# A change to a kernel

A Trainium2 kernel in raw Bass. Each change is traced through the code before it is run; then its result is given, and at the end why.

## The inputs

From the reference program:

~~~python
D_MODEL = 1024
BATCH = 1
SEQ = 256
DEPTH = 1
GRID_W = 64
CTX_LEN = 256
MLA_HEADS = 8
MLA_Q_RANK = 256
MLA_KV_RANK = 256
MLA_NOPE = 64
MLA_ROPE = 32
MLA_V = 64
MLA_SCALE = (MLA_NOPE + MLA_ROPE) ** -0.5
Q_BLOCK = 128
RET_HEADS = 4
RET_DK = 128
RET_DV = 128
RET_CHUNK = 128
D_FF = 2816
CONV_WIDTH = 3
ROPE_BASE = 10000.0
EPS = 1e-6
MLA_WIDTH = MLA_HEADS * MLA_V
RET_WIDTH = RET_HEADS * RET_DV
MIX_WIDTH = MLA_WIDTH + RET_WIDTH
IN_SIZES = (MLA_Q_RANK, MLA_KV_RANK, MLA_ROPE, RET_HEADS * RET_DK, RET_HEADS * RET_DK, RET_WIDTH, RET_WIDTH)
IN_SPLITS = tuple(int(v) for v in np.cumsum(IN_SIZES)[:-1])
IN_COLS = int(sum(IN_SIZES))
CHUNK = 64
D_MIX = D_MODEL
SWA_HEAD_DIM = 64
SWA_HEADS = (D_MIX // 2) // SWA_HEAD_DIM
SWA_KV_HEADS = 2
SWA_WIDTH = SWA_HEADS * SWA_HEAD_DIM
SWA_KV_WIDTH = SWA_KV_HEADS * SWA_HEAD_DIM
WINDOW = 128
WINDOW_CHUNKS = WINDOW // CHUNK
HGRN_HEAD_DIM = 128
HGRN_WIDTH = D_MIX - SWA_WIDTH
D_IN = sum(IN_SIZES_2)
MEM_LEN = 256
def setup_inputs(seed=0):
    out = dict(first_inputs(seed))
    for name, value in second_inputs(seed + 1).items():
        if name != "x":
            out[name + "_2"] = value
    return out
def setup_inputs(seed=0):
    import zlib
    import numpy as np
    out = dict(_drawn_inputs(seed))
    spreads = {}
    factors = {'g_norm1': 7.161,
     'g_q': 8.0,
     'g_kv': 8.0,
     'g_ret': 8.0,
     'g_norm2': 6.408,
     'conv_b': 6.005,
     'sinks_2': 64.0,
     'hgrn_lb_2': 5.966}
    for name, (base, spread) in spreads.items():
        noise = np.random.default_rng([zlib.crc32(name.encode()), seed]).standard_normal(out[name].shape)
        drawn = base * np.exp(spread * noise) if base else spread * noise
        out[name] = __import__('jax').numpy.asarray(drawn.astype(out[name].dtype))
    for name, factor in factors.items():
        out[name] = (out[name] * factor).astype(out[name].dtype)
    return out
~~~

## The kernel

This version passes the check below. Parts that the changes do not touch are left out, as marked.

~~~python
import math
from contextlib import ExitStack
import concourse.bass as bass
import numpy as np
from concourse import mybir
F32 = mybir.dt.float32
F32R = mybir.dt.float32r
U32 = mybir.dt.uint32
ALU = mybir.AluOpType
ACT = mybir.ActivationFunctionType
AX_X = mybir.AxisListType.X
P = 128
# ... lines 13 to 33 left out
UNIT = 1024
NRAW = 6
NSPLIT = 3
# ... lines 37 to 39 left out
C_RCOS = C_ONES + 128
# ... lines 41 to 53 left out
def constants():
# ... lines 55 to 69 left out
    full = np.concatenate([r, r, q, q], axis=1)
    c[:, C_MCOS:C_MSIN] = np.cos(full).reshape(T, P, ROPE).transpose(1, 0, 2).reshape(P, -1)
    c[:, C_MSIN:C_WEXP] = np.sin(full).reshape(T, P, ROPE).transpose(1, 0, 2).reshape(P, -1)
# ... lines 73 to 86 left out
        at = C_SWA + t * P
# ... lines 88 to 92 left out
VEC = {}
# ... lines 94 to 104 left out
        _at += _n
SUMMED = (4, 5, 6, 7, 8, 9, 10, 11)
# ... lines 107 to 117 stand in the diff
    out = []
    def add(name, kind, matrix, c0, cols, kt=KD, nk=2):
        out.append((name, kind, kt, nk, cols, [(0, cols, matrix, c0)]))
    def ada(ps):
        for p in ps:
            add(f"ada{p}", "sum" if p in SUMMED else "direct", a["w_ada"], 512 * p, 512)
    ada((0, 2, 1, 3))
    add("cq", "rows", a["w_in"], 0, 256, nk=4)
    add("rq", "rows", a["w_in"], 544, 512)
    add("ckvpe", "rows", a["w_in"], 256, 256 + ROPE)
    add("rk", "rows", a["w_in"], 544 + 512, 512)
    add("rv", "rows", a["w_in"], 544 + 1024, 512)
    add("rg", "rows", a["w_in"], 544 + 1536, 512)
# ... lines 131 to 134 left out
    ada(SUMMED)
    for p in range(2):
        add(f"wout{p}", "rows", a["w_out"], 512 * p, 512)
    add("wk0", "cols", a["wk_x_2"], 0, 512)
    for p in range(NFF):
        w = a["w_up"]
        out.append((f"up{p}", "cols", KD, 2, 512, [(0, 256, w, 256 * p), (256, 256, w, FF + 256 * p)]))
# ... lines 142 to 144 left out
    add("wk1", "cols", a["wk_x_2"], 512, 512)
    add("fh", "cols", w, 1280, 512)
    add("qa", "cols", w, 0, 512)
    add("qh", "cols", w, 768, 512)
    add("kva", "kva", w, 512, 256, nk=4)
# ... lines 150 to 155 left out
    for p in range(2):
        add(f"wq{p}", "cols", a["wq_x_2"], 512 * p, 512)
# ... lines 158 to 165 left out
NORMS = [("x1", D, 1), ("ctx", D, 1), ("cq", 256, 1), ("ckv", 256, 1), ("ckvc", 256, 1), ("mem", D, 1),
         ("x2", D, 2), ("final", D, 4), ("mixpost", D, 2), ("xpre", D, 1), ("xpost", D, 2), ("ffnpre", D, 1),
         ("ffnpost", D, 2)]
WIDTH = {name: w for name, w, _ in NORMS}
PARTS = {name: n for name, _, n in NORMS}
SUMS_BEFORE, _sums = {}, 0
for _name, _, _n in NORMS:
    SUMS_BEFORE[_name] = _sums
    _sums += T * _n
POWS = ["x1", "ctx", "cq", "ckv", "ckvc", "mem", "ret", "x2", "final", "hgrn",
        "mixpost0", "mixpost1", "xpre", "xpost0", "xpost1", "ffnpre", "ffnpost0", "ffnpost1"]
POW = {name: n for n, name in enumerate(POWS)}
SLOT_NAMES = [name for name in POWS if name[-1] != "1" or name == "x1"]
SLOT = {name: n for n, name in enumerate(SLOT_NAMES)}
POW_COLS = {**{f"{name}{t}": 1 for name in ("mixpost", "xpost", "ffnpost") for t in range(T)}, "ret": 8, "hgrn": 8, "final": 4}
ROUNDS = ([("mla", t, h) for t in range(T) for h in range(MLA_H)]
# ... lines 182 to 186 left out
UNSCALED = ("xpre", "ffnpre")
SHIFTED = ("x1", "ctx", "x2")
SHARED = ("x1", "ctx")
GAIN_OF = {"mem": "g_mem_2", "cq": "g_q", "ckv": "g_kv", "ckvc": "g_kv", "mix": "g_mix_pre_2",
           "xpre": "g_x_pre_2", "ffnpre": "g_ffn_pre_2"}
MLA_PANELS = (6, 7, 8, 9)
FILLERS = {"mla": tuple(f"ada{p}" for p in MLA_PANELS), "swa": ("ih", "gh", "wv0"), "x": ()}
# ... lines 194 to 201 left out
def copied_by_dve(kind, n):
    return kind != "mla" and n % 2 == 1
# ... lines 204 to 210 stand in the diff
    per = 2 if kind == "x" else 8
    return (kind, t, h // per), h % per, h % per == per - 1
def build(nc, a, const, out):
    panels = plan_panels(a)
    units, units_of, summed, direct = [], {name: [] for name, *_ in panels}, [], []
    def add_unit(name, k0, nk, cols, sources, kind):
        units_of[name].append(len(units))
        units.append((name, k0, nk, cols, sources))
        summed.append(kind == "sum")
        direct.append(kind == "direct")
    sums = [(name, k0, nk, cols, sources, kind) for p in SUMMED for name, kind, kt, nk, cols, sources in panels
            if name == f"ada{p}" for k0 in range(0, kt, nk)]
    for name, kind, kt, nk, cols, sources in panels:
        if kind == "sum":
            continue
        for n, k0 in enumerate(LATE_FIRST.get(name, range(0, kt, nk))):
            for other, m in EARLIER.get((name, n), ()):
                _, kind_, _, nk_, cols_, sources_ = next(x for x in panels if x[0] == other)
                add_unit(other, m * nk_, nk_, cols_, sources_, kind_)
            if any((name, n) in early for early in EARLIER.values()):
                continue
            add_unit(name, k0, nk, cols, sources, kind)
            for _ in range(SUMS_BESIDE.get((name, n), 0)):
                add_unit(*sums.pop(0))
    assert not sums
    last_unit = {name: us[-1] for name, us in units_of.items()}
    first_unit = {name: us[0] for name, us in units_of.items()}
    split_units = [u for u in range(len(units)) if not summed[u] and not direct[u]]
    split_of = {u: n for n, u in enumerate(split_units)}
    ends = set(last_unit.values())
# ... lines 241 to 250 stand in the diff
    with ExitStack() as ctx:
        base = (nc.sbuf_base + 63) // 64 * 64
        at = [base]
        top = [0]
        def sb(name, shape, dt=F32):
            nbytes = (int(np.prod(shape[1:])) * 4 + 31) // 32 * 32
            t = nc.alloc_sbuf_tensor_at(name, shape, dt, offset=at[0])
            at[0] += nbytes
            top[0] = max(top[0], at[0])
            return t
        w_hi = [sb(f"w_hi{i}", [P, UNIT], F32R) for i in range(NSPLIT)]
        w_lo = [sb(f"w_lo{i}", [P, UNIT], F32R) for i in range(NSPLIT)]
# ... lines 263 to 268 stand in the diff
        c_parts_at = at[0]
        c_cols = sb("c_cols", [P, KD, 32])
        at[0] = c_parts_at
# ... lines 272 to 285 left out
        hcT_lo = sb("hcT_lo", [P, KD, TOK], F32R)
        after_hc = at[0]
        vrow = [sb(f"vrow{g}", [P, P]) for g in range(len(VEC_GROUPS))]
        in_ctx = sb("in_ctx", [P, T, D])
        at[0] = shared
        ckvT_hi = sb("ckvT_hi", [P, 2, 2 * TOK], F32R)
        ckvT_lo = sb("ckvT_lo", [P, 2, 2 * TOK], F32R)
        xi_f = sb("xi_f", [P, RH, TOK])
        assert at[0] <= after_hc
# ... lines 295 to 300 stand in the diff
        after_rows = at[0]
        at[0] = after_hc
# ... lines 303 to 306 left out
        at[0] = after_rows
# ... lines 308 to 312 left out
        at[0] = decay_at
        kT1 = sb("kT1", [P, MLA_H // 2, 2 * TOK])
        assert at[0] <= after_ret
        at[0] = after_ret
# ... lines 317 to 320 left out
        at[0] = h_at
# ... lines 322 to 324 left out
        at[0] = h_at
        kT0 = sb("kT0", [P, MLA_H // 2, 2 * TOK])
        kT = (kT0, kT1)
        at[0] = epoch + 4 * (C_END - C_E1 + 3 * D)
# ... lines 329 to 335 left out
        at[0] = epoch
# ... lines 337 to 359 left out
        at[0] = qs_at
        sxqT = sb("sxqT", [P, KD, TOK])
        at[0] = qs_at
        mix_row = sb("mix_row", [P, T, D])
        at[0] = end
# ... lines 365 to 367 left out
        at[0] = top[0]
# ... lines 369 to 374 stand in the diff
        cqT_hi = sb("cqT_hi", [P, 2, TOK], F32R)
        cqT_lo = sb("cqT_lo", [P, 2, TOK], F32R)
        at[0] = fbuf_at
        fbuf = sb("fbuf", [P, 2, 2, TOK])
        k0 = sb("k0", [P, C_RCOS])
        ident = k0[:, C_ID:C_ID + P]
        sel_col = k0[:, C_SEL:C_SEL + 4]
        ones = k0[:, C_ONES:C_ONES + P]
        vcol = [sb(f"vcol{g}", [P, sum(n for _, n in vs)]) for g, vs in enumerate(VEC_GROUPS)]
# ... lines 384 to 404 left out
        at[0] = prob_at
        rstate = sb("rstate", [P, 2, 512])
# ... lines 407 to 417 stand in the diff
        filled = [sem(f"filled{i}") for i in range(8)]
# ... lines 419 to 423 left out
        in_conv = sem("in_conv")
# ... lines 425 to 429 left out
        in_ctxx = sem("in_ctxx")
# ... lines 431 to 495 left out
        def multiplied(eng, i):
            group, _, last = group_of(ROUNDS[i])
# ... lines 498 to 511 left out
        def unit_view(t, u):
            _, _, nk, cols, _ = units[u]
            return t[:, 0:nk * cols]
# ... lines 515 to 587 left out
        def _(pe):
# ... lines 589 to 608 left out
            def halves_of_unit(u, nk):
                slot = split_of[u] % NSPLIT
                return (unit_view(w_hi[slot], u).rearrange("p (k n) -> p k n", k=nk),
                        unit_view(w_lo[slot], u).rearrange("p (k n) -> p k n", k=nk))
            def keep_busy(o, n):
                for _ in range(n):
                    pe.transpose(o, ident, ident)
            def panel(name, outs, step, before=None):
                _, kind, kt, nk, cols, _ = next(x for x in panels if x[0] == name)
# ... lines 618 to 697 left out
            def turn(name, wait_src=None, pairs=None, banks=None):
                src = turn_src(name)
                kt = next(x[1] for x in TURNS if x[0] == name)
                if name in UNSCALED:
                    pass
                elif wait_src is None:
                    rows_scaled(pe, name)
                else:
                    wait_src()
                if name in UNSCALED:
                    ps_ = list(pairs or range(kt // 2))
                    for p in ps_:
                        claim(("turn", name, p), banks[p % len(banks)] if banks else next_small())
                    for t in range(T):
                        if t:
                            keep_busy(ps(("turn", name, ps_[0]))[:, P:2 * P], BUSY.get(name, 0))
                        for p in ps_:
                            pe.wait_ge(res_ready, RES[BEFORE[name]] - 2 * T + 2 * t + p // 2 + 1)
                            o = ps(("turn", name, p))
                            for kk in range(2):
                                c = (kk * T + t) * P
                                ins = pe.transpose(o[:, c:c + P], src(t, 2 * p + kk), ident)
                            if t == T - 1:
                                fill(ins, ("turn", name, p))
                    return
                for p in pairs or range(kt // 2):
                    use = ("turn", name, p)
                    o = claim(use, banks[p % len(banks)] if banks else next_small())
                    for kk in range(2):
                        for t in range(T):
                            c = (kk * T + t) * P
                            ins = pe.transpose(o[:, c:c + P], src(t, 2 * p + kk), ident)
                    fill(ins, use)
            def turn_before(name):
                done = set()
                def before(k):
                    if k // 2 not in done:
                        done.add(k // 2)
# ... lines 736 to 738 left out
            def turn_vectors(g, b=None):
                n = vcol[g].shape[1]
                o = claim(("vec", g), next_small() if b is None else b)
# ... lines 742 to 745 left out
                else:
                    pe.wait_ge(in_conv, 16 * 4)
                fill(pe.transpose(o[:, 0:n], vrow[g][0:n, :], ident[0:n, 0:n]), ("vec", g))
# ... lines 749 to 756 stand in the diff
                        ins = pe.matmul(ps(use)[j:j + 32, 0:TOK], c_cols[:, k0 + kk, :],
                                        w[:, kk, half * TOK:(half + 1) * TOK],
                                        start=u == first_unit[name], stop=u == last_unit[name])
                if u == last_unit[name]:
                    fill(ins, use)
                else:
                    ins.then_inc(direct_used, 1)
            def sum_spread(p, b=None):
                use = ("spread", p)
                o = claim(use, next_small() if b is None else b)
                m = sum_of(p)
                pe.wait_ge(unit_ready, by_dve[last_unit[f"ada{p}"]])
# ... lines 769 to 774 left out
            def ada_spread(p, b):
                use = ("spread", p)
                o = claim(use, b)
                emptied(pe, (f"ada{p}", 0))
                for off in range(2):
                    ins = pe.matmul(o[:, 4 * off:4 * off + 4], ada_row(p)[:, off * P:(off + 1) * P], sel_col,
                                    start=True, stop=True)
                fill(ins, use)
            turn_vectors(0, 4)
            for p, b in ((0, 0), (2, 1), (1, 6), (3, 7)):
                claim((f"ada{p}", 0), b)
            idle = ps(("ada3", 0))[:, 0:P]
            keep_busy(idle, BUSY["start"])
            pe.wait_ge(csilu_ready, 3)
            for u in units_of["ada0"]:
                direct_unit(u)
                keep_busy(idle, BUSY["ada"])
            turn_vectors(1, 2)
            pe.wait_ge(in_sel, 16)
            ada_spread(0, 3)
# ... lines 795 to 819 stand in the diff
            ada_spread(3, 6)
            turn("x1", None, range(2, 3), (7,))
            next(rg)
            turn("x1", None, range(3, 4), (6,))
            next(rq)
            next(rg)
            run(cq)
            run(rg)
# ... lines 828 to 834 stand in the diff
            run(ckvpe)
            rk = rows_steps("rk", hT_hi, hT_lo, None, cT, b=0)
            for _ in range(3):
                next(rk)
            turn("mem")
            run(rk)
            rv = rows_steps("rv", hT_hi, hT_lo, None, cT, b=4)
            for _ in range(3):
                next(rv)
            turn("cq", None, None, (0,))
            run(rv)
            rows_panel("uq0", cqT_hi, cqT_lo, turn_before("cq"))
            turn("ckv", None, None, (2,))
            turn("ckvc", None, None, (3,))
            for what, src in (("rk", rk_row), ("rq", rq_row)):
                for t in range(T):
                    use = ("rT", what, t)
                    o = claim(use, next_small())
                    pe.wait_ge(ret_row_ready, 2 * (what == "rk") + t + 1)
# ... lines 854 to 856 left out
            for d, kd in enumerate((rkf, rkb)):
                use = ("rstate", d)
                o = claim(use, next_small())
                for t in range(T):
                    emptied(pe, ("rk", T + t))
                    emptied(pe, ("rv", T + t))
# ... lines 863 to 867 left out
            for what in ("rk", "rq"):
# ... lines 869 to 877 left out
            rows_panel("uq1", cqT_hi, cqT_lo)
# ... lines 879 to 930 left out
            def attend(kind, work=()):
                rounds = [r for r in ROUNDS if r[0] == kind]
                start = ROUND[rounds[0]]
                def score(r):
                    i = ROUND[r]
                    _, t, h = r
# ... lines 937 to 969 left out
                def times_values(r):
                    i = ROUND[r]
                    _, t, h = r
                    group, at_, last = group_of(r)
# ... lines 974 to 978 left out
                    nk = key_tiles(kind, t)
# ... lines 980 to 1011 left out
            def mixed(kind, sem_):
                for t in range(T):
                    emptied(pe, ("o", kind, t, 0))
                if sem_ is not None:
# ... lines 1016 to 1184 left out
            for _ in range(LEAD["swa"]):
# ... lines 1186 to 1230 left out
            gated_rows("ffnpre")
        @block.sync
# ... lines 1233 to 1241 stand in the diff
                        ready(sp, (units[v][0], 0))
                    else:
                        sp.wait_ge(direct_used, inner_direct[v])
                dst = unit_view(raw[slot], u).rearrange("p (k n) -> p k n", k=nk)
# ... lines 1246 to 1252 stand in the diff
                            sp.dma_start(vrow[g][r:r + n, :], vec_src[name]).then_inc(done, 16)
                for t in range(T):
                    if u == (1, 3)[t]:
                        sp.dma_start(res[:, t, :], a["x"][t * P:(t + 1) * P, :]).then_inc(in_x[t], 16)
                if u == units_of["rg"][2]:
                    sp.dma_start(in_ctx[:, :, :], a["ctx"].rearrange("(t p) d -> p t d", p=P)).then_inc(in_ctxx, 16)
                if u == last_unit["qa"]:
# ... lines 1260 to 1266 stand in the diff
                    sp.wait_ge(gate_zero, 1)
                    sp.dma_start(gate[0:1, 0, :], a["b_ada"][2 * D:3 * D].partition_broadcast(1)).then_inc(in_gate, 16)
# ... lines 1269 to 1275 left out
        def _(pool):
# ... lines 1277 to 1280 left out
            for n, name in enumerate(POWS):
                r, c = (SLOT[name], 0) if name in SLOT else (SLOT[name[:-1] + "0"], 1)
                w = c + POW_COLS.get(name, T)
# ... lines 1284 to 1286 left out
        def _(act):
# ... lines 1288 to 1293 left out
            fed = [0]
            def feed(name, held=0):
                feed_units(reach(last_unit[name] + 1 if name else 0, held))
            def feed_units(stop):
                while fed[0] < min(stop, len(units)):
                    u = fed[0]
                    fed[0] += 1
# ... lines 1301 to 1310 stand in the diff
                while summed[n] or direct[n]:
                    n += 1
                feed_units(n + 1 if stop is None else min(n + 1, stop))
            for name, _ in VEC_GROUPS[0]:
                g, r, n = VEC[name]
                act.dma_start(vrow[g][r:r + n, :], vec_src[name]).then_inc(in_c, 16)
            act.dma_start(k0[:, C_SEL:C_RCOS], const[:, C_SEL:C_RCOS]).then_inc(in_sel, 16)
# ... lines 1318 to 1329 left out
            def turn(name, after=None, pairs=None):
                kt = next(x[1] for x in TURNS if x[0] == name)
                hi, _, c = turn_dst(name)
                limit = reach(last_unit[after] + 1, 1) if after else 0
                if name in GAIN_OF:
                    emptied(act, ("vec", VEC[GAIN_OF[name]][0]))
                for p in pairs or range(kt // 2):
                    if p != 1:
                        feed_one(limit)
                    use = ("turn", name, p)
                    dst = hi[:, 2 * p:2 * p + 2, c:c + TOK]
                    if name in SHIFTED:
                        emptied(act, use)
                        act.activation(dst, fbuf[:, p % 2, :, :], ACT.Copy).then_inc(turn_hi, 1)
                        continue
                    ready(act, use)
                    if name in GAIN_OF:
                        act.activation(hi[:, 2 * p, c:c + TOK], ps(use)[:, 0:TOK], ACT.Copy,
                                       scale=vec(GAIN_OF[name], 2 * p))
                        act.activation(hi[:, 2 * p + 1, c:c + TOK], ps(use)[:, TOK:2 * TOK], ACT.Copy,
                                       scale=vec(GAIN_OF[name], 2 * p + 1)).then_inc(turn_hi, 1)
                    else:
                        act.activation(dst, ps(use)[:, :].rearrange("p (k t) -> p k t", k=2),
                                       ACT.Copy).then_inc(turn_hi, 1)
            def full(name, p):
                use = ("turn", name, p)
                ready(act, use)
                act.wait_ge(acol_ready, ACOLS[name, p // 2])
                before = turn_lo_at[name, p] - 2
                if before > 0:
                    act.wait_ge(turn_lo, before)
                for kk in range(2):
                    gain, shift = gain_shift(name, 2 * p + kk)
                    ins = act.activation(fbuf[:, p % 2, kk, :], ps(use)[:, kk * TOK:(kk + 1) * TOK], ACT.Identity,
                                         scale=gain, bias=shift)
                free(ins, use)
# ... lines 1366 to 1371 left out
            for i, name in enumerate(("c", "c_ctx")):
                _, c, n = VEC[name]
                act.activation(c_cols[:, :, i], ps(use)[:, c:c + n], ACT.Silu).then_inc(csilu_ready, 1)
            _, c, n = VEC["c"]
# ... lines 1376 to 1383 left out
            for name, _ in VEC_GROUPS[1]:
                g, r, n = VEC[name]
                act.dma_start(vrow[g][r:r + n, :], vec_src[name]).then_inc(in_vec, 16)
            def ada(p):
                use = (f"ada{p}", 0)
                ready(act, use)
                free(act.activation(ada_row(p), ps(use)[:, 0:TOK], ACT.Copy), use)
            for t in range(T):
                act.wait_ge(in_x[t], 16)
                square("x1", 0, t, res[:, t, :])
                if t == 0:
# ... lines 1395 to 1409 stand in the diff
            full("x1", 3)
            turn("x1", None, range(3, 4))
            feed_units(last_unit["cq"] + 1)
# ... lines 1413 to 1415 left out
            feed_units(last_unit["rg"] + 1)
            scale_row("ctx", in_ctx[:, 1, :], in_ctx[:, 1, :])
            feed_units(last_unit["rq"] + 1)
            for t in range(T):
# ... lines 1420 to 1432 stand in the diff
            act.dma_start(row[:, :, :], a["mem_2"].rearrange("(t p) d -> p t d", p=P)).then_inc(in_mem, 16)
            feed("rq")
            for t in range(T):
                emptied(act, ("cq", t))
                square("cq", 0, t, cq_row[:, t, :])
            feed("ckvpe")
            for t in range(2 * T):
                use = ("ckvpe", t)
# ... lines 1441 to 1443 left out
            for t in range(2 * T):
                emptied(act, ("ckvpe", t))
# ... lines 1446 to 1449 left out
            feed_units(last_unit["rk"] + 1)
# ... lines 1451 to 1464 left out
            feed("rk", 1)
            for h in range(RH):
# ... lines 1467 to 1474 stand in the diff
                dst = rv_row if t < T else rvc_row
# ... lines 1476 to 1478 left out
            for t in range(T):
                use = ("rT", "rq", t)
# ... lines 1481 to 1484 left out
            for p in range(2):
                feed_units(min(reach(last_unit[f"uq{p}"] + 1), last_unit["ukv1"] + 1))
# ... lines 1487 to 1491 left out
            def copy_gate(p):
                use = ("spread", p)
# ... lines 1494 to 1497 left out
            for p in range(2):
                feed_units(last_unit["ukv1"] + 1)
# ... lines 1500 to 1521 left out
            def attend(kind, events={}):
# ... lines 1523 to 1525 left out
                base_unit = first_unit[FILLERS[kind][0]] if kind == "swa" else None
                def exponentials(r):
                    i = ROUND[r]
                    _, t, h = r
                    n = key_tiles(kind, t) * P
                    src = fbuf[:, i % 2, 0, 0:n] if kind == "swa" else ps(("score",) + r)[:, 0:n]
# ... lines 1532 to 1704 left out
            feed_units(last_unit["wv1"] + 1)
            turn("xpre", "wv1")
            feed("wv1")
            square_res("xpre", "mixpost")
            copy_row("wv1", Vx[:, :, 512:])
            for p in range(2):
                feed(f"wq{p}", p)
# ... lines 1712 to 1722 left out
            turn("ffnpre")
            feed_units(first_unit["gu0"] + NSPLIT)
            square_res("ffnpre", "xpost")
# ... lines 1726 to 1730 left out
            act.wait_ge(rstd_ready, POW["ffnpre"] + 1)
            for p in range(NFF):
                feed_units(last_unit[f"gu{p}"] + 1)
                if p:
                    round_product(p - 1)
                feed(f"gu{p}", 1)
                for t in range(T):
# ... lines 1738 to 1740 left out
                    act.activation(sg[:, p % 2, t, :], ps((f"gu{p}", t))[:, 0:TOK], ACT.Silu,
                                   scale=rstd[:, SLOT["ffnpre"], t:t + 1]).then_inc(sg_ready, 1)
                feed(f"gu{p}")
# ... lines 1744 to 1750 left out
        def _(dve):
# ... lines 1752 to 1757 left out
            fed = [0]
            def feed(name, held=0):
                feed_units(reach(last_unit[name] + 1 if name else 0, held))
            def accumulate(u, ks=None):
# ... lines 1762 to 1770 stand in the diff
                    elif chunk in GATES:
                        for p in SUM_AFTER.get(chunk, ()):
                            ready(dve, ("spread", p))
                        dve.wait_ge(in_gate, 32)
                        ins = dve.scalar_tensor_tensor(acc, w, csilu[:, 0, 0:1], gate_of(chunk), ALU.mult, ALU.add)
                    else:
                        for p in SUM_AFTER.get(chunk, ()):
                            ready(dve, ("spread", p))
                        ins = dve.tensor_scalar(acc, w, csilu[:, 0, 0:1], None, ALU.mult)
                    if k < k0 + nk - 1:
# ... lines 1781 to 1783 left out
            def feed_units(stop):
                while fed[0] < min(stop, len(units)):
                    u = fed[0]
                    fed[0] += 1
                    if direct[u]:
                        continue
                    if summed[u]:
                        if units[u][1]:
                            dve.wait_ge(unit_ready, by_dve[u] - 1)
                        k0, nk = units[u][1:3]
                        accumulate(u, range(k0 + 1, k0 + nk) if units[u - 1][0].startswith("down") else None)
                        continue
                    if units[u][0].startswith("down") and u + 1 < len(units) and summed[u + 1]:
                        if units[u + 1][1]:
                            dve.wait_ge(unit_ready, by_dve[u] - 1)
# ... lines 1799 to 1805 stand in the diff
                n = SLOT[name]
# ... lines 1807 to 1828 left out
            def turn(name, after=None, pairs=None, events={}):
                kt = next(x[1] for x in TURNS if x[0] == name)
                hi, lo, c = turn_dst(name)
                scaled = name in SHIFTED
                limit = reach(last_unit[after] + 1, 1) if after else 0
                def full(p):
                    use = ("turn", name, p)
                    ready(dve, use)
                    before = turn_lo_at[name, p] - 2 if p >= 2 else turn_lo_at[name, 0] - 1
                    if before:
                        dve.wait_ge(turn_lo, before)
                    if name in SHARED:
                        dve.wait_ge(acol_ready, ACOLS[name, p // 2])
                    for kk in range(2):
                        gain, shift = gain_shift(name, 2 * p + kk)
                        src = ps(use)[:, kk * TOK:(kk + 1) * TOK]
                        ins = dve.tensor_scalar(fbuf[:, p % 2, kk, :], src, gain, shift, ALU.mult, ALU.add)
                    free(ins, use)
                def rest(p):
                    use = ("turn", name, p)
                    h, l = hi[:, 2 * p:2 * p + 2, c:c + TOK], lo[:, 2 * p:2 * p + 2, c:c + TOK]
                    dve.wait_ge(turn_hi, turn_hi_at[name, p])
                    if scaled:
                        dve.tensor_tensor(l, fbuf[:, p % 2, :, :], h.bitcast(F32), ALU.subtract).then_inc(turn_lo, 1)
                    elif name in GAIN_OF:
                        for kk in range(2):
                            ins = dve.scalar_tensor_tensor(l[:, kk, :], ps(use)[:, kk * TOK:(kk + 1) * TOK],
                                                           vec(GAIN_OF[name], 2 * p + kk), h[:, kk, :].bitcast(F32),
                                                           ALU.mult, ALU.subtract)
                        free(ins, use)
                    else:
                        free(dve.tensor_tensor(l, ps(use)[:, :].rearrange("p (k t) -> p k t", k=2), h.bitcast(F32),
                                               ALU.subtract), use)
                chosen = list(pairs or range(kt // 2))
                feed_units(min(fed[0] + 1, limit))
                if scaled:
                    full(chosen[0])
                for p in chosen:
                    if scaled and p + 1 in chosen and not full_by_act(name, p + 1):
                        full(p + 1)
                    if p in events:
                        events[p]()
                    rest(p)
                    if p in (1, 2):
                        feed_units(min(fed[0] + 1, limit))
# ... lines 1874 to 1877 left out
            def spread(p):
                use = ("spread", p)
# ... lines 1880 to 1898 left out
            variance("x1")
            columns(1)
            scale_rows("x1", [res[:, 0, :]], [row[:, 0, :]])
            emptied(dve, ("vec", 1))
# ... lines 1903 to 1910 stand in the diff
            gain_column(0, modc[:, 8:16], "g_norm1", [("spread", 1), ("spread", 3)], slice(KD // 2, KD))
            turn("x1", None, range(2, 4), {3: lambda: feed_units(units_of["rg"][2] + 1)})
            gain_column(2, modx[:, 8:16], "g_norm1", [])
            feed_units(last_unit["cq"] + 1)
            variance("ctx")
# ... lines 1916 to 1923 stand in the diff
                return dve.tensor_tensor(dst1, a1, b0, ALU.add)
# ... lines 1925 to 1946 left out
            feed("rq")
            dve.wait_ge(in_k1, 16)
            for t in range(T):
                rope_ret(("rq", t), t, rq_row)
# ... lines 1951 to 1958 left out
            feed("ckvpe")
            for name in ("cq", "ckv", "ckvc"):
                variance(name)
# ... lines 1962 to 1967 stand in the diff
            step(dve.tensor_tensor(lbc[:, 3, :], lbc[:, 1, :], lbc[:, 2, :], ALU.add))
# ... lines 1969 to 1998 left out
            for t in range(T):
# ... lines 2000 to 2011 stand in the diff
                ready(dve, use)
                for d, dst in enumerate((rkf, rkb)):
                    for h in range(RH):
# ... lines 2015 to 2023 stand in the diff
                free(dve.tensor_copy(rkT[:, :, t * P:(t + 1) * P], ps(use)[:, :].rearrange("p (h t) -> p h t", h=RH)), use)
# ... lines 2025 to 2036 left out
            feed_units(min(reach(last_unit["uq0"] + 1), last_unit["ukv1"] + 1))
            dve.wait_ge(xi_ready, 2 * RH)
            for t in range(T):
                emptied(dve, ("rT", "rq", t))
            for d in range(2):
                dve.tensor_tensor(xi[d][:, :, :], xi[d][:, :, :], rqT[:, :, :], ALU.mult).then_inc(qx_ready, 1)
            feed_units(last_unit["ukv1"] + 1)
# ... lines 2044 to 2049 left out
            for t in range(T):
                emptied(dve, ("rg", t))
                step(dve.tensor_tensor(sgate[:, t, :], sgate[:, t, :], g_ret[:, :], ALU.mult))
            def more_sums(n):
                feed_units(fed[0] + n)
            for t in range(2 * T):
                emptied(dve, ("ckvpe", t))
# ... lines 2057 to 2102 left out
            def attend(kind, events={}):
# ... lines 2104 to 2106 left out
                def maxima(r):
                    i = ROUND[r]
                    _, t, h = r
# ... lines 2110 to 2155 left out
            def divide(r):
                kind, t, _ = r
                group, n, _ = group_of(r)
# ... lines 2159 to 2411 left out
            dve.wait_ge(rstd_ready, POW["ffnpre"] + 1)
# ... lines 2413 to 2426 left out
                    free(dve.scalar_tensor_tensor(prod_row(p, t), ps(use)[:, TOK:], rstd[:, SLOT["ffnpre"], t:t + 1],
                                                  sg[:, p % 2, t, :], ALU.mult, ALU.mult), use)
# ... lines 2429 to 2449 left out
~~~

## The check

Each version is built for the chip and then run in the instruction-level simulator with its race detector on. The run must end, and the outputs must be finite and agree with the reference within bounds. A version can fail by a data race, a semaphore race, a deadlock, NaN or inf, wrong values, a read of memory that it has not written, or a refusal by the build. The simulator fills memory that was never written with NaN and refuses most reads of bytes that still belong to an earlier tile.

## Change 1, to the kernel above

~~~diff
--- before.py
+++ after.py
@@ -107,11 +107,10 @@
 GATES = (4, 5, 10, 11)
 SUM_AFTER = {8: (4, 5), 10: (6, 7)}
 SUMS_BESIDE = {**{(name, n): 1 for name in ("rk", "rv") for n in range(4) if name == "rv" or n % 2},
-               ("rv", 3): 2, ("uq0", 0): 1, ("ukv1", 0): 14,
+               ("uq0", 0): 1, ("uq1", 0): 1, ("ukv1", 0): 14,
                ("wout1", 0): 1, ("wout1", 1): 1,
                **{(f"down{p}", n): 1 for p, n in ((0, 0), (0, 2), (0, 4), (0, 6), (0, 8), (0, 10), (1, 4), (1, 6))}}
-EARLIER = {("ada1", 0): (("cq", 0),), ("ada1", 1): (("rq", 0),), ("ada1", 2): (("rq", 1),),
-           ("ada3", 2): (("rg", 0),), ("cq", 1): (("rg", 1), ("rq", 2), ("rg", 2)), ("rq", 3): (("rg", 3),),
+EARLIER = {("ada1", 0): (("rq", 0), ("cq", 0)), ("ada3", 0): (("rq", 1), ("rg", 0)), ("cq", 1): (("rg", 1), ("rq", 2), ("rg", 2)), ("rq", 3): (("rg", 3),),
            ("wout2_0", 0): (("wv1", 0), ("wv1", 1)),
            ("wo0", 0): (("wo0", 0), ("wo0", 1), ("wo1", 0))}
 def plan_panels(a):
@@ -204,7 +203,7 @@
 SWA_DENSE = (0, 1, 2, 3, 4, 5, 6, 9, 11, 13, 15)
 def swa_units(n):
     return LEAD["swa"] + sum(r < n for r in SWA_DENSE)
-BUSY = {"score": 8, "start": 24, "spread": 8, "ada": 4, "ffnpre": 14, "gu0": 8}
+BUSY = {"score": 8, "start": 18, "spread": 22, "ada": 2, "ffnpre": 14, "gu0": 8}
 BY_ROW_TILE = ("wout2_1", "wo1", "dn1")
 def group_of(r):
     kind, t, h = r
@@ -241,10 +240,17 @@
     inner = np.cumsum([u not in ends and not summed[u] and not direct[u] for u in range(len(units))]).tolist()
     by_dve = np.cumsum([not d for d in direct]).tolist()
     inner_direct = np.cumsum([u not in ends and direct[u] for u in range(len(units))]).tolist()
-    landed, _count = {}, [0] * NRAW
+    early = units_of["ada1"] + units_of["ada3"]
+    landed, slot_of, held_by, _count, _owner, _ring = {}, {}, {}, [0] * (NRAW + len(early)), {}, 0
     for u, (_, _, _, _, sources) in enumerate(units):
-        _count[u % NRAW] += 16 * len(sources)
-        landed[u] = _count[u % NRAW]
+        if u in early:
+            slot = NRAW + early.index(u)
+        else:
+            slot = _ring % NRAW
+            _ring += 1
+        _count[slot] += 16 * len(sources)
+        landed[u], slot_of[u], held_by[u] = _count[slot], slot, _owner.get(slot)
+        _owner[slot] = u
     def reach(u, held=0):
         n = sum(x < u for x in split_units) + NSPLIT - 1 - held
         return split_units[min(n, len(split_units) - 1)] + 1
@@ -263,6 +269,9 @@
         h_at = at[0]
         hT_hi = sb("hT_hi", [P, KD, TOK], F32R)
         hT_lo = sb("hT_lo", [P, KD, TOK], F32R)
+        memT_at = at[0]
+        early_raw = [sb(f"raw{NRAW + i}", [P, UNIT]) for i in range(2)]
+        at[0] = memT_at
         memT_hi = sb("memT_hi", [P, KD, TOK], F32R)
         epoch = at[0]
         gate = sb("gate", [P, 2, D])
@@ -295,6 +304,9 @@
         at[0] = after_hc
         rk_row = sb("rk_row", [P, T, 512])
         rq_row = sb("rq_row", [P, T, 512])
+        rkf_at = at[0]
+        early_raw += [sb(f"raw{NRAW + i}", [P, UNIT]) for i in range(4, len(early))]
+        at[0] = rkf_at
         rkf = sb("rkf", [P, T, 512])
         rkb = sb("rkb", [P, T, 512])
         rvc_row = sb("rvc_row", [P, T, 512])
@@ -369,6 +381,9 @@
         raw = [sb(f"raw{i}", [P, UNIT]) for i in range(NRAW)]
         res = sb("res", [P, T, D])
         row = sb("row", [P, T, D])
+        memT_at = at[0]
+        early_raw += [sb(f"raw{NRAW + i}", [P, UNIT]) for i in range(2, 4)]
+        at[0] = memT_at
         memT_lo = sb("memT_lo", [P, KD, TOK], F32R)
         junk = sb("junk", [P, D])
         fbuf_at = at[0]
@@ -407,11 +422,12 @@
         rtmp = sb("rtmp", [P, 2, 512])
         assert at[0] == after_prob
         akz = (akT, fbuf[:, :, 1, :])
+        raw += early_raw[4:6] + early_raw[:4] + early_raw[6:]
         assert top[0] <= nc.sbuf_usable_end, (top[0], nc.sbuf_usable_end)
         bank = [ctx.enter_context(nc.psum_tensor(f"bank{i}", [P, 512], F32)) for i in range(8)]
         def sem(name):
             return ctx.enter_context(nc.semaphore(name))
-        raw_landed = [sem(f"raw_landed{i}") for i in range(NRAW)]
+        raw_landed = [sem(f"raw_landed{i}") for i in range(NRAW + len(early))]
         w_hi_ready = sem("w_hi_ready")
         unit_ready = sem("unit_ready")
         w_used = sem("w_used")
@@ -749,8 +765,8 @@
             def direct_unit(u):
                 name, k0, nk, cols, _ = units[u]
                 use = (name, 0)
-                pe.wait_ge(raw_landed[u % NRAW], landed[u])
-                w = unit_view(raw[u % NRAW], u).rearrange("p (k n) -> p k n", k=nk)
+                pe.wait_ge(raw_landed[slot_of[u]], landed[u])
+                w = unit_view(raw[slot_of[u]], u).rearrange("p (k n) -> p k n", k=nk)
                 for kk in range(nk):
                     for half in range(2):
                         j = 32 * (2 * kk + half)
@@ -795,25 +811,23 @@
             for u in units_of["ada2"][:3]:
                 direct_unit(u)
                 keep_busy(idle, BUSY["ada"])
+            direct_unit(last_unit["ada2"])
             turn("x1", None, range(1), (4,))
-            direct_unit(last_unit["ada2"])
+            ada_spread(2, 2)
             turn("x1", None, range(1, 2), (5,))
-            ada_spread(2, 2)
-            keep_busy(idle, BUSY["spread"])
-            direct_unit(units_of["ada1"][0])
             keep_busy(idle, BUSY["spread"])
             cT = (hcT_hi, hcT_lo)
             x1_before = turn_before("x1")
             cq = rows_steps("cq", hT_hi, hT_lo, x1_before, b=0)
             rq = rows_steps("rq", hT_hi, hT_lo, x1_before, b=2)
             rg = rows_steps("rg", hT_hi, hT_lo, x1_before, b=4)
+            next(rq)
             next(cq)
-            direct_unit(units_of["ada1"][1])
-            next(rq)
-            for u in units_of["ada1"][2:]:
+            for u in units_of["ada1"]:
                 direct_unit(u)
             next(rq)
             ada_spread(1, 6)
+            next(rg)
             for u in units_of["ada3"]:
                 direct_unit(u)
             next(rg)
@@ -828,7 +842,7 @@
             turn("ctx", None, None, (6, 7, 0, 1))
             run(rq)
             ckvpe = rows_steps("ckvpe", hT_hi, hT_lo, turn_before("ctx"), cT, b=4)
-            for _ in range(2):
+            for _ in range(3):
                 next(ckvpe)
             for g in range(2, len(VEC_GROUPS)):
                 turn_vectors(g, g - 2)
@@ -1233,9 +1247,9 @@
         def _(sp):
             sp.dma_start(ident, const[:, C_ID:C_ID + P]).then_inc(in_ident, 16)
             for u, (name, k0, nk, cols, sources) in enumerate(units):
-                slot = u % NRAW
-                if u >= NRAW:
-                    v = u - NRAW
+                slot = slot_of[u]
+                if held_by[u] is not None:
+                    v = held_by[u]
                     if not direct[v]:
                         sp.wait_ge(unit_ready, by_dve[v])
                     elif v in ends:
@@ -1246,7 +1260,7 @@
                 for c0, width, matrix, m0 in sources:
                     src = matrix[k0 * P:(k0 + nk) * P, m0:m0 + width].rearrange("(k p) n -> p k n", p=P)
                     sp.dma_start(dst[:, :, c0:c0 + width], src).then_inc(raw_landed[slot], 16)
-                for group, done, at_unit in ((2, in_conv, last_unit["rq"]), (3, in_conv, last_unit["rq"])):
+                for group, done, at_unit in ((2, in_conv, last_unit["ckvpe"]), (3, in_conv, last_unit["ckvpe"])):
                     if u == at_unit:
                         for name, _ in VEC_GROUPS[group]:
                             g, r, n = VEC[name]
@@ -1260,7 +1274,7 @@
                     sp.wait_ge(res_ready, RES["down"])
                     for n, g in enumerate(("g_mix_post_2", "g_x_post_2", "g_ffn_post_2")):
                         sp.dma_start(g_post[:, n, :], a[g].partition_broadcast(P)).then_inc(in_post, 16)
-                if u == last_unit["ada3"] + 4:
+                if u == units_of["ckvpe"][1]:
                     sp.dma_start(lgam[:, :], a["ret_decay"].partition_broadcast(P)).then_inc(in_decay, 16)
                     sp.dma_start(k1[:, :], const[:, C_RCOS:C_E1]).then_inc(in_k1, 16)
                     sp.dma_start(g_ret[:, :], a["g_ret"].partition_broadcast(P)).then_inc(in_gains, 16)
@@ -1301,10 +1315,10 @@
                     if summed[u] or direct[u]:
                         continue
                     n = split_of[u]
-                    act.wait_ge(raw_landed[u % NRAW], landed[u])
+                    act.wait_ge(raw_landed[slot_of[u]], landed[u])
                     if n >= NSPLIT:
                         released(act, split_units[n - NSPLIT])
-                    act.activation(unit_view(w_hi[n % NSPLIT], u), unit_view(raw[u % NRAW], u),
+                    act.activation(unit_view(w_hi[n % NSPLIT], u), unit_view(raw[slot_of[u]], u),
                                    ACT.Copy).then_inc(w_hi_ready, 1)
             def feed_one(stop=None):
                 n = fed[0]
@@ -1395,15 +1409,16 @@
                     ada(0)
             scale_row("x1", res[:, 1, :], row[:, 1, :])
             ada(2)
+            feed_units(first_unit["rq"] + 1)
+            turn("x1", None, range(1))
+            full("x1", 1)
             feed_units(first_unit["cq"] + 1)
-            full("x1", 1)
-            turn("x1", None, range(2))
-            feed_units(first_unit["rq"] + 1)
+            turn("x1", None, range(1, 2))
             feed_units(units_of["rq"][1] + 1)
+            feed_units(first_unit["rg"] + 1)
             ada(1)
-            feed_units(first_unit["rg"] + 1)
+            feed_units(units_of["rg"][1] + 1)
             ada(3)
-            feed_units(units_of["rg"][1] + 1)
             feed_units(units_of["rq"][2] + 1)
             turn("x1", None, range(2, 3))
             feed_units(units_of["rg"][2] + 1)
@@ -1420,13 +1435,13 @@
                 use = ("cq", t)
                 ready(act, use)
                 free(act.activation(cq_row[:, t, :], ps(use)[:, 0:256], ACT.Copy), use)
+            feed_units(units_of["ckvpe"][1] + 1)
             full("ctx", 1)
             turn("ctx", None, range(2))
             for t in range(T):
                 use = ("rg", t)
                 ready(act, use)
                 free(act.activation(sgate[:, t, :], ps(use)[:, :], ACT.Silu), use)
-            feed_units(first_unit["ckvpe"] + 1)
             full("ctx", 3)
             turn("ctx", None, range(2, 4))
             ready(act, ("turn", "x1", 3))
@@ -1467,8 +1482,9 @@
                 act.wait_ge(decay_ready, h + 1)
                 act.activation(decay[:, h, :, :], decay[:, h, :, :], ACT.Exp).then_inc(decay_exp_ready, 1)
             xi_tables(1)
+            feed_units(last_unit["uq0"] + 1)
+            turn("cq")
             feed("rv", 1)
-            turn("cq")
             for t in range(2 * T):
                 use = ("rv", t)
                 ready(act, use)
@@ -1762,9 +1778,9 @@
                 name, k0, nk, cols, _ = units[u]
                 chunk = int(name[3:])
                 acc = sum_of(chunk)
-                dve.wait_ge(raw_landed[u % NRAW], landed[u])
+                dve.wait_ge(raw_landed[slot_of[u]], landed[u])
                 for k in ks or range(k0, k0 + nk):
-                    w = raw[u % NRAW][:, (k - k0) * cols:(k - k0 + 1) * cols]
+                    w = raw[slot_of[u]][:, (k - k0) * cols:(k - k0 + 1) * cols]
                     if k:
                         settle()
                         ins = dve.scalar_tensor_tensor(acc, w, csilu[:, 0, k:k + 1], acc, ALU.mult, ALU.add)
@@ -1799,7 +1815,7 @@
                         accumulate(u + 1, range(units[u + 1][1], units[u + 1][1] + 1))
                     n = split_of[u]
                     dve.wait_ge(w_hi_ready, n + 1)
-                    dve.tensor_tensor(unit_view(w_lo[n % NSPLIT], u), unit_view(raw[u % NRAW], u),
+                    dve.tensor_tensor(unit_view(w_lo[n % NSPLIT], u), unit_view(raw[slot_of[u]], u),
                                       unit_view(w_hi[n % NSPLIT], u).bitcast(F32), ALU.subtract).then_inc(unit_ready, 1)
             def variance(name):
                 c, w, parts = SUMS_BEFORE[name], WIDTH[name], PARTS[name]
@@ -1903,8 +1919,9 @@
             spread(0)
             spread(2)
             gain_column(0, modc[:, 8:16], "g_norm1", [("spread", 0), ("spread", 2)], slice(0, KD // 2))
-            turn("x1", None, range(2), {0: lambda: feed_units(first_unit["cq"] + 1)})
-            feed_units(units_of["rq"][1] + 1)
+            turn("x1", None, range(2), {0: lambda: feed_units(first_unit["rq"] + 1),
+                                         1: lambda: feed_units(first_unit["cq"] + 1)})
+            feed_units(first_unit["rg"] + 1)
             spread(1)
             feed_units(units_of["rg"][1] + 1)
             spread(3)
@@ -1916,8 +1933,8 @@
             feed_units(last_unit["rg"] + 1)
             scale_rows("ctx", [in_ctx[:, 0, :]], [in_ctx[:, 0, :]])
             feed_units(last_unit["rq"] + 1)
+            feed_units(units_of["ckvpe"][1] + 1)
             turn("ctx", None, range(2))
-            feed_units(first_unit["ckvpe"] + 1)
             turn("ctx", None, range(2, 4))
             def turn_pairs(dst0, dst1, a0, a1, b0, b1):
                 step(dve.tensor_tensor(dst0, a0, b1, ALU.subtract))
@@ -1962,6 +1979,7 @@
             scale_rows("cq", [cq_row[:, t, :] for t in range(T)], [cq_row[:, t, :] for t in range(T)])
             scale_rows("ckv", [ckv_row[:, t, :] for t in range(T)], [ckv_row[:, t, :] for t in range(T)])
             scale_rows("ckvc", [ckv_row[:, T + t, :] for t in range(T)], [ckv_row[:, T + t, :] for t in range(T)])
+            feed_units(last_unit["rk"] + 1)
             variance("mem")
             scale_rows("mem", [row[:, 0, :]], [row[:, 0, :]])
             dve.wait_ge(lb_exp_ready, 1)
@@ -2000,12 +2018,11 @@
                 emptied(dve, ("ckvpe", t))
                 step(rope_mla(kpe_row[:, t:t + 1, :], t, 1))
                 settle()
-            feed_units(last_unit["rk"] + 1)
             turn("mem")
             feed("rk", 1)
             for t in range(T):
                 rope_ret(("rk", t), t, rk_row)
-            feed_units(fed[0] + 1)
+            feed_units(units_of["rv"][2] + 1)
             dve.wait_ge(wctx_ready, 8)
             for t in range(T):
                 use = ("rk", T + t)
@@ -2015,9 +2032,10 @@
                         ins = dve.tensor_scalar(dst[:, t, h * P:(h + 1) * P], ps(use)[:, h * P:(h + 1) * P],
                                                 wctx[:, d, h, t:t + 1], RET_SCALE, ALU.mult, ALU.mult)
                 free(ins, use)
-                feed_units(fed[0] + 1)
-            feed("rv", 1)
+                feed_units(units_of["rv"][3] + 1)
+            feed_units(last_unit["uq0"] + 1)
             turn("cq")
+            feed_units(last_unit["uq1"] + 2)
             for t in range(T):
                 use = ("rT", "rk", t)
                 ready(dve, use)
~~~

### Trace

1. Hunks in order.
- Plan: `SUMS_BESIDE` counts change. `EARLIER` becomes rq0, cq0 before ada1 and rq1, rg0 before ada3.
- `BUSY`: filler transposes only.
- `early`, `slot_of`, `held_by`, `landed`: the ada1 and ada3 units leave the 6-slot ring and get 8 private slots.
- `early_raw`: two buffers over `memT_hi`, four from `rkf_at`, two over `memT_lo`. `raw +=` fixes their order. `raw_landed` grows to 14 semaphores.
- PE: `direct_unit` indexes by slot; x1 turns, spreads and rq/cq/rg steps are reordered, and one more ckvpe step runs before the vector turns.
- SP: slot waits use `held_by`; the vector and constant DMAs move later.
- ACT and DVE: feeds are reordered, with slot indices replaced.

2. Sum budget. KD is 8 and nk is 2, so eight summed panels give 32 units. New `SUMS_BESIDE`: rk odd 2, rv 4, uq0 1, uq1 1, ukv1 14, wout1 2, down 8. The total is 32, so `assert not sums` holds.

3. Unit order by hand. ada0 is u0-3 and ada2 is u4-7. Before ada1 come rq0 = u8 and cq0 = u9; ada1 is u10-13. Before ada3 come rq1 = u14 and rg0 = u15; ada3 is u16-19. Before cq1 come rg1 = u20, rq2 = u21, rg2 = u22; cq1 = u23. Then rg3 = u24, rq3 = u25, and ckvpe from u26. `LATE_FIRST` is left out, and this order assumes it does not name these panels.

4. Ring slots. ada0 takes 0-3 and ada2 takes 4, 5, 0, 1. Then rq0 2, cq0 3, rq1 4, rg0 5, rg1 0, rq2 1, rg2 2. Owners: rq1 follows u4, rg0 u5, rg1 u6, rq2 u7, and rg2 follows u8 (rq0). Each early slot is used once, so `held_by` is None and its `landed` is 16.

5. Does the start deadlock? ACT runs `feed_units(first_unit["rq"] + 1)`, which converts rq0 before `turn("x1", None, range(1))`. DVE feeds rq0 in event 0 and cq0 in event 1; PE takes rq then cq. rg0 is split number 3 and reuses the w slot of rq0, which PE releases in its first `next(rq)`, ahead of ada1. rg1 is split number 4 and needs cq0 released, which PE also passes before ada1. ACT feeds rg1 before `ada(3)`, and DVE feeds it before `spread(3)`. PE needs only rg0 before ada3. No cycle appears in the printed lines.

6. Which buffer does each early slot name? `early_raw` is appended as raw6, raw7 (over memT_hi), raw10, raw11, raw12, raw13 (from rkf_at), raw8, raw9 (over memT_lo). `early_raw[4:6] + early_raw[:4] + early_raw[6:]` gives slot 6 = raw12, 7 = raw13, 8 = raw6, 9 = raw7, 10 = raw10, 11 = raw11, 12 = raw8, 13 = raw9. Thus ada1 uses raw12, raw13, raw6, raw7 and ada3 uses raw10, raw11, raw8, raw9. Each is 4096 bytes, and a unit is 2*512*4 = 4096, so shapes fit.

7. Do the memT overlays collide? Each pair is 8192 bytes, the size of `memT_hi` or `memT_lo` (8*256*4). Both are filled by `turn("mem")`, far after `ada(3)` and `spread(3)` on ACT and DVE. Those wait on PE's last ada3 matmul, and the matmuls complete in program order per the Trainium skill's TensorE page. Closed.

8. What lies at `rkf_at`? From `after_hc`, `rk_row` takes 0-4096 and `rq_row` 4096-8192, so raw10 is 8192-12288, raw11 12288-16384, raw12 16384-20480, raw13 20480-24576. raw13 passes the end of `rvc_row` into the bytes from `after_rows`, whose tenants are left out.

9. The same origin carries another overlay: `after_hc = at[0]`, then `vrow` for each group, then `in_ctx = sb("in_ctx", [P, T, D])`. Each `vrow` is 128*4 = 512 bytes. SP loads groups 2 and 3, so at least four groups exist, 2048 bytes. With four groups `in_ctx` spans 2048-10240. It overlaps raw10 in 8192-10240, which is the tail of `in_ctx[:, 1, :]` and the kk = 0 half of ada3's first unit. Even a single group would leave an overlap, since `in_ctx` itself is 8192 bytes and starts after `vrow`.

10. Are those uses ordered? ada3's first unit, u16, is fetched by SP with no slot wait: `slot_of[16]` is 10 and `held_by` is None. PE reads it in `direct_unit` after `pe.wait_ge(raw_landed[slot_of[u]], landed[u])`. The other writer is SP's `if u == units_of["rg"][2]: sp.dma_start(in_ctx[:, :, :], ...)`, at u22, with no wait of its own.

11. Waits SP has passed by u22, including that iteration, after those for ada0's units: for rq1 and rg0, `direct_used` at `inner_direct[4]` = 4 and `inner_direct[5]` = 5; for rg1, `inner_direct[6]` = 6; for rq2, `ready(sp, ("ada2", 0))`; for rg2, `unit_ready` at `by_dve[8]` = 1. The last is met once DVE has converted rq0, in event 0 of its x1 turn. None of them names ada1 or ada3.

12. Could unit_ready 1 imply that PE has read u16? DVE reaches rq0 after `spread(0)` and `spread(2)`. PE must still do `next(rq)`, `next(cq)`, four ada1 units, another `next(rq)`, `ada_spread(1, 6)` and `next(rg)` before `for u in units_of["ada3"]`. The first `next(rq)` itself consumes the rq0 conversion. So the `in_ctx` DMA is released well before PE's read of raw10, with no edge back.

13. Could sharing the SP queue order the two DMAs? The Trainium skill's DMA page says DMAs issued from one engine are not ordered on completion; only the full semaphore count is. SP never waits on `raw_landed[10]`. Hence the u16 write and the `in_ctx` write are unordered, and so are the `in_ctx` write and PE's matmul operand read. In the old plan ada3 sat in the ring buffers, apart from `in_ctx`, so this overlap is new.

14. Remaining places. raw11 and raw12 start at 12288, beyond the end of `in_ctx`. The rkf, rkb and rvc writes on DVE and ACT come after `spread(3)` or `ada(3)`, so those overlays close. Moving vector groups 2 and 3 to the last ckvpe unit still feeds `in_conv`, which PE awaits after three ckvpe steps. The fourth ckvpe unit's ring slot belongs to cq1, already converted by then, so no cycle arises. Space: the early buffers sit in overlaid regions, and the total cannot be formed.

15. Weighing. The finding that counts is the overlap of `raw10` with `in_ctx`, written by a DMA released by rq0's conversion while ada3's first unit is in flight or unread. It stands on every schedule, because no semaphore joins the two, and it comes early in the kernel. Wrong modulation values could follow, but the race detector should report the unordered accesses first. The forecast is a data race.

Verdict before the run: it fails with a data race (chance of passing: 8 in 100).

### Result

The version failed with a data race.

~~~text
RaceCondition: Single-core race (core 0)
WRITE(in_ctx_78) without proper synchronization with prior op WRITE(raw10_84) that updates raw_landed10 to 16, but this WRITE only waited on raw_landed10 >= 0. Both are SDMA packets (numbered per (queue, engine) ring, over the whole run, in the order their producers registered them): prior is packets on HWDGE queue of SP (qSPDynamicHW) engines 0,1,2,3,4,5,6,7,8,9,10,11,12,13,14,15 (#19 on engine 0); current is packets on HWDGE queue of SP (qSPDynamicHW) engines 0,1,2,3,4,5,6,7,8,9,10,11,12,13,14,15 (#26 on engine 0): same ring (engine 0), but no packet from #19 up to (not including) #26 carrie [cut]
Prior Instruction I-5754 :  SP DMACopy out=[dt.float32@raw10_84_set:[[1024, 128], [512, 2], [1, 512]]] in=[dt.float32@w_ada_dram_set+1536:[[6144, 128], [786432, 2], [1, 512]]] queue=qSPDynamicHW mode=Copy oob_is_err=True cce_op=AluOpType.bypass single_packet=False ant_dge_precooked=True  update:S[raw_landed10]+=16
Current Instruction I-5764 :  SP DMACopy out=[dt.float32@in_ctx_78_set:[[2048, 128], [1024, 2], [1, 1024]]] in=[dt.float32@ctx_dram_set:[[1024, 128], [131072, 2], [1, 1024]]] queue=qSPDynamicHW mode=Copy oob_is_err=True cce_op=AluOpType.bypass single_packet=False ant_dge_precooked=True  update:S[in_ctxx]+=16
~~~

## Trying a fix

Steps 9 to 13 found this. The current WRITE is the `in_ctx` DMA, #26 on engine 0; the prior WRITE fills `raw10`, #19, with `raw_landed10` at 16 and waited only >= 0. SP must await PE's last ada3 matmul, which also covers PE's reads.

~~~diff
--- before.py
+++ after.py
@@ -1270,4 +1270,5 @@
                         sp.dma_start(res[:, t, :], a["x"][t * P:(t + 1) * P, :]).then_inc(in_x[t], 16)
                 if u == units_of["rg"][2]:
+                    ready(sp, ("ada3", 0))
                     sp.dma_start(in_ctx[:, :, :], a["ctx"].rearrange("(t p) d -> p t d", p=P)).then_inc(in_ctxx, 16)
                 if u == last_unit["qa"]:
~~~

PE waits for every ada3 landing and fills `("ada3", 0)` after its last matmul, so the added wait orders both the `raw10` write and its reads before `in_ctx`. PE's path there needs only units up to u19, already issued, and ACT and DVE need nothing past rg1, so no cycle appears. No space or count changes. Tenants of the left-out lines, at `after_rows` especially, remain the main risk. Chance of passing: 77 in 100.

The patched version failed with a data race.

~~~text
RaceCondition: Single-core race (core 0)
WRITE(w_hi2_51) without proper synchronization with prior op READ(w_hi2_51) which is PE instruction #237, but this WRITE is only synchronized with PE instructions through #228.
Prior Instruction I-469 :  PE Matmult out=[dt.float32@bank3_set:[[512, 128], [1, 512]]] in=[dt.float32r@w_hi2_51_set:[[1024, 128], [1, 512]], dt.float32r@hT_lo_56_set+1152:[[2048, 128], [1, 128]]] start_tensor_calc=False stop_tensor_calc=False tile_size=(128, 128) tile_position=(0, 0) 
Current Instruction I-6505 : ACT Activation wait:S[w_used]>=6 out=[dt.float32r@w_hi2_51_set:[[1024, 128], [1, 1024]]] in=[dt.float32@raw4_140_set:[[1024, 128], [1, 1024]], 0, 1, 0] func=ActivationFunctionType.Copy  update:S[w_hi_ready]++1
~~~

### A second try, on top of the first

The first fault is gone; a second one now shows. The current write is rg3's w_hi conversion: split number 8, `w_hi2`, from `raw4`. It must await split 5, rq2, through `w_used` >= 6, a count in plan order: rq0, cq0, rq1, rg0, rg1, rq2. PE consumes otherwise. The change added `next(rg)` before ada3 and kept three later ones, so they run rg1, rg2 and rg3, with rg2 ahead of rq2. The sixth increment is rg2's, while #237 is rq2's read into `bank3`. rg3 also precedes cq1. A repair must restore rg1, rq2, rg2, cq1, rg3. Dropping the `next(rg)` between x1 turns 2 and 3 does so, keeps the new early rg0, and matches the ACT and DVE feeds.

~~~diff
--- before.py
+++ after.py
@@ -834,5 +834,4 @@
             ada_spread(3, 6)
             turn("x1", None, range(2, 3), (7,))
-            next(rg)
             turn("x1", None, range(3, 4), (6,))
             next(rq)
~~~

PE then consumes rq0, cq0, rq1, rg0, rg1, rq2, rg2, cq1, rg3, rq3, the plan's order, so the sixth `w_used` increment is rq2's own. `run(rg)` takes rg3. Turn 3 needs only bank 6, emptied by `spread(3)`, so nothing new can wait in a circle. Left-out buffer tenants at `after_rows` and the reordered later feeds can still hide a fault. Chance of passing: 80 in 100.

The patched version passed the check.

The run confirms both edits together; the version was not run on a chip. They cure the faults: SP's wait orders the ada3 writes and PE's reads before `in_ctx`, and PE follows the plan's order again. Given up are SP's fetches from cq1 on while ada3 is unread, and rg2's place ahead of rq2. "Turn 3 needs only bank 6" is incomplete: `turn` also calls `rows_scaled(pe, name)`, already met by the earlier x1 turns. "SP must await PE's last ada3 matmul" asks too much: only ada3's first unit lies in `raw10`, so a wait for that unit's `direct_used` increment would order the reads and the landing. "A repair must restore rg1, rq2, rg2, cq1, rg3" is also too strict: the reported fault asks only for rq2 ahead of rg2, because cq1 and rg3 are last units, which `inner` does not count. The body of `rows_steps` is left out; that each `next` takes one unit is inferred, and it fits both runs.

## Why change 1 failed

Two rules decide the case. The first is in the Trainium skill's DMA page: a DMA's write is ordered after an earlier DMA's write through the earlier one's full completion semaphore, not by a common queue. SP may take that order at first hand or, as in the first patch, through PE, whose ada3 matmuls follow their landings. Before the change, ada3's units lay in the ring buffers, apart from `in_ctx`.

The second rule is that of a shared count: a wait for at least a count covers a unit only if each increment that it did not count is ordered after the wait or after the increments that it counted. `w_used` is one count for all the inner split units, and nothing but PE's own order holds rg2's increment behind rq2's, so PE has to use rq2 first. Before the change the three `next(rg)` after ada3 were rg0, rg1 and rg2, and the last of them stood after `next(rq)` had taken rq2.

A chip could be harmed. PE multiplies from `raw10` after the `in_ctx` DMA is released, so context rows can stand in for weights, or late weights can overwrite context rows.

The trace in hindsight. The forecast was right. Step 9 decided it by laying out two overlays from `after_hc`; steps 10 to 13 found the missing edge, and the message confirms it.

One false detail: step 14 says "raw11 and raw12 start at 12288". Only raw11 does; raw12 starts at 16384 by step 8's own sum. Its conclusion stands.

Step 5 looks for a cycle but never compares PE's use order with the unit order. The added `next(rg)` put rg2 (u22) before rq2 (u21), and the first try's run showed the result as a second race. The first try's forecast missed it too.

Step 3 assumes that the left-out `LATE_FIRST` names none of these panels; nothing in the runs contradicts it. Step 8's doubt about the tenants under raw13 brought no report in the patched version, which kept that overlay and passed.

To carry over. When a buffer is overlaid on memory that looks free until later, lay out in bytes every allocation made from each shared origin, and for each overlapping DMA find what orders it. A common issuing queue does not order a write or a read after an earlier write. When a consumer's steps are moved, recount its order against every shared count: an increment that a wait does not count must come after that wait or after the increments that it counts.
